# Convolutional FFN: overlapping the last gate/up evacuation of each chunk with the start of the down projection

A Trainium2 kernel in Tile, reviewed for correctness before it was run.

## The reference

~~~python
import jax, jax.numpy as jnp
from jax import lax
import numpy as np
D_MODEL = 2048
BATCH = 1
SEQ = 256
DEPTH = 2
DEC_BATCH = 8
DEC_SEQ = 4
PAST_LEN = 2048
PAGE_SIZE = 128
N_MIXERS = 2
N_ATTN = (DEPTH + 1) // 2
N_CONV = DEPTH // 2
N_HEADS = 16
HEAD_DIM = D_MODEL // N_HEADS
N_KV_HEADS = 4
ROT_DIM = HEAD_DIM // 4
ROPE_THETA = 500000.0
N_IDX_HEADS = 16
IDX_DIM = 64
IDX_ROT_DIM = IDX_DIM // 4
IDX_W_SCALE = (N_IDX_HEADS * IDX_DIM) ** -0.5
TOPK_MAX = 256
Q_BLOCK = 128
CONV_WIDTH = 31
D_FF = 5632
FFN_CONV_WIDTH = 3
LN_EPS = 1e-5
DN_ALPHA = (2 * DEPTH) ** 0.25
DN_BETA = (8 * DEPTH) ** -0.25
Q_COLS = N_HEADS * HEAD_DIM
KV_COLS = N_KV_HEADS * HEAD_DIM
QI_COLS = N_IDX_HEADS * IDX_DIM
IN_COLS = Q_COLS + 2 * KV_COLS + QI_COLS + IDX_DIM + N_IDX_HEADS
kernel_name = 'dsa_conformer_convffn_deepnorm_step'
def layer_norm(x, g, b):
    xf = x.astype(jnp.float32)
    mu = jnp.mean(xf, axis=-1, keepdims=True)
    var = jnp.mean(jnp.square(xf - mu), axis=-1, keepdims=True)
    return ((xf - mu) * lax.rsqrt(var + LN_EPS) * g.astype(jnp.float32) + b.astype(jnp.float32)).astype(x.dtype)
def rope_angles(pos, rot_dim):
    inv = ROPE_THETA ** (-jnp.arange(0, rot_dim, 2, dtype=jnp.float32) / rot_dim)
    ang = pos.astype(jnp.float32)[:, None] * inv[None, :]
    return jnp.cos(ang), jnp.sin(ang)
def apply_partial_rope(x, cos, sin):
    half = cos.shape[-1]
    x1 = x[..., :half].astype(jnp.float32)
    x2 = x[..., half:2 * half].astype(jnp.float32)
    r1 = (x1 * cos - x2 * sin).astype(x.dtype)
    r2 = (x2 * cos + x1 * sin).astype(x.dtype)
    return jnp.concatenate([r1, r2, x[..., 2 * half:]], axis=-1)
def project_attn(x, w_in):
    p = x @ w_in
    lead = x.shape[:-1]
    o1 = Q_COLS
    o2 = o1 + KV_COLS
    o3 = o2 + KV_COLS
    o4 = o3 + QI_COLS
    o5 = o4 + IDX_DIM
    q = p[..., :o1].reshape(*lead, N_HEADS, HEAD_DIM)
    k = p[..., o1:o2].reshape(*lead, N_KV_HEADS, HEAD_DIM)
    v = p[..., o2:o3].reshape(*lead, N_KV_HEADS, HEAD_DIM)
    qi = p[..., o3:o4].reshape(*lead, N_IDX_HEADS, IDX_DIM)
    ki = p[..., o4:o5]
    wi = p[..., o5:]
    return q, k, v, qi, ki, wi
def rope_all(q, k, qi, ki, pos):
    c, s = rope_angles(pos, ROT_DIM)
    ci, si = rope_angles(pos, IDX_ROT_DIM)
    return (apply_partial_rope(q, c[:, None], s[:, None]),
            apply_partial_rope(k, c[:, None], s[:, None]),
            apply_partial_rope(qi, ci[:, None], si[:, None]),
            apply_partial_rope(ki, ci, si))
def index_select(qi, wi, ki, q_pos, key_pos, k_sel):
    dots = jnp.einsum('thd,sd->ths', qi, ki, preferred_element_type=jnp.float32)
    score = jnp.einsum('th,ths->ts', wi.astype(jnp.float32) * IDX_W_SCALE, jax.nn.relu(dots))
    causal = key_pos[None, :] <= q_pos[:, None]
    _, idx = lax.top_k(jnp.where(causal, score, -jnp.inf), k_sel)
    valid = key_pos[idx] <= q_pos[:, None]
    return idx, valid
def attend_selected(q, k_sel, v_sel, valid):
    tq = q.shape[0]
    qg = q.reshape(tq, N_KV_HEADS, N_HEADS // N_KV_HEADS, HEAD_DIM)
    s = jnp.einsum('tngd,tsnd->tngs', qg, k_sel, preferred_element_type=jnp.float32) * (HEAD_DIM ** -0.5)
    s = jnp.where(valid[:, None, None, :], s, -jnp.inf)
    p = jax.nn.softmax(s, axis=-1)
    o = jnp.einsum('tngs,tsnd->tngd', p.astype(v_sel.dtype), v_sel)
    return o.reshape(tq, N_HEADS * HEAD_DIM)
def attn_layer_prompt(x, w_in, w_out):
    B, T, _ = x.shape
    q, k, v, qi, ki, wi = project_attn(x, w_in)
    pos = jnp.arange(T, dtype=jnp.int32)
    q, k, qi, ki = rope_all(q, k, qi, ki, pos)
    k_sel = min(TOPK_MAX, T // 4)
    nb = T // Q_BLOCK
    qb = q.reshape(B * nb, Q_BLOCK, N_HEADS, HEAD_DIM)
    qib = qi.reshape(B * nb, Q_BLOCK, N_IDX_HEADS, IDX_DIM)
    wib = wi.reshape(B * nb, Q_BLOCK, N_IDX_HEADS)
    b_ids = jnp.repeat(jnp.arange(B, dtype=jnp.int32), nb)
    blk_ids = jnp.tile(jnp.arange(nb, dtype=jnp.int32), B)
    def one_block(args):
        q_blk, qi_blk, wi_blk, b, blk = args
        q_pos = blk * Q_BLOCK + jnp.arange(Q_BLOCK, dtype=jnp.int32)
        idx, valid = index_select(qi_blk, wi_blk, ki[b], q_pos, pos, k_sel)
        return attend_selected(q_blk, k[b][idx], v[b][idx], valid)
    o = lax.map(one_block, (qb, qib, wib, b_ids, blk_ids))
    y = o.reshape(B, T, Q_COLS) @ w_out
    return y, k, v, ki
def attn_layer_sample(x, cache_k, cache_v, cache_ki, page_table, w_in, w_out):
    Bd, Tn, _ = x.shape
    q, k, v, qi, ki, wi = project_attn(x, w_in)
    pos_new = PAST_LEN + jnp.arange(Tn, dtype=jnp.int32)
    q, k, qi, ki = rope_all(q, k, qi, ki, pos_new)
    ki_past = cache_ki[page_table].reshape(Bd, PAST_LEN, IDX_DIM)
    ki_all = jnp.concatenate([ki_past, ki], axis=1)
    key_pos = jnp.arange(PAST_LEN + Tn, dtype=jnp.int32)
    k_sel = min(TOPK_MAX, (PAST_LEN + Tn) // 4)
    def one_seq(q_s, qi_s, wi_s, ki_s, k_new, v_new, pages):
        idx, valid = index_select(qi_s, wi_s, ki_s, pos_new, key_pos, k_sel)
        in_past = (idx < PAST_LEN)[..., None, None]
        past_idx = jnp.minimum(idx, PAST_LEN - 1)
        phys = pages[past_idx // PAGE_SIZE]
        off = past_idx % PAGE_SIZE
        new_idx = jnp.clip(idx - PAST_LEN, 0, Tn - 1)
        k_s = jnp.where(in_past, cache_k[phys, off], k_new[new_idx])
        v_s = jnp.where(in_past, cache_v[phys, off], v_new[new_idx])
        return attend_selected(q_s, k_s, v_s, valid)
    o = jax.vmap(one_seq)(q, qi, wi, ki_all, k, v, page_table)
    y = o.reshape(Bd, Tn, Q_COLS) @ w_out
    return y, k, v, ki
def causal_dwconv(x_pad, w, b):
    c = x_pad.shape[-1]
    y = lax.conv_general_dilated(x_pad, w[:, None, :], window_strides=(1,), padding='VALID',
                                 dimension_numbers=('NWC', 'WIO', 'NWC'), feature_group_count=c)
    return y + b
def conformer_conv(x, hist, w_pw1, b_pw1, w_dw, b_dw, ln_g, ln_b, w_pw2, b_pw2):
    a, gate = jnp.split(x @ w_pw1 + b_pw1, 2, axis=-1)
    a = a * jax.nn.sigmoid(gate)
    a_pad = jnp.concatenate([hist, a], axis=1)
    h = jax.nn.silu(layer_norm(causal_dwconv(a_pad, w_dw, b_dw), ln_g, ln_b))
    return h @ w_pw2 + b_pw2, a_pad[:, -(CONV_WIDTH - 1):]
def conv_ffn(x, hist, w_gate, w_up, w_c, b_c, w_down):
    g = x @ w_gate
    g_pad = jnp.concatenate([hist, g], axis=1)
    h = jax.nn.silu(causal_dwconv(g_pad, w_c, b_c)) * (x @ w_up)
    return h @ w_down, g_pad[:, -(FFN_CONV_WIDTH - 1):]
def run_trunk(x, attn_fn, conv_hist, ffn_hist, w_pw1, b_pw1, w_dw, b_dw, ln_conv_g, ln_conv_b,
              w_pw2, b_pw2, w_ffn_gate, w_ffn_up, w_ffn_conv, b_ffn_conv, w_ffn_down,
              ln_mix_g, ln_mix_b, ln_ffn_g, ln_ffn_b):
    ks, vs, kis, convs, ffns = [], [], [], [], []
    for i in range(DEPTH):
        j = i // N_MIXERS
        if i % N_MIXERS == 0:
            m, k, v, ki = attn_fn(j, x)
            ks.append(k)
            vs.append(v)
            kis.append(ki)
        else:
            m, c_state = conformer_conv(x, conv_hist[j], w_pw1[j], b_pw1[j], w_dw[j], b_dw[j],
                                        ln_conv_g[j], ln_conv_b[j], w_pw2[j], b_pw2[j])
            convs.append(c_state)
        x = layer_norm(DN_ALPHA * x + m, ln_mix_g[i], ln_mix_b[i])
        f, g_state = conv_ffn(x, ffn_hist[i], w_ffn_gate[i], w_ffn_up[i], w_ffn_conv[i],
                              b_ffn_conv[i], w_ffn_down[i])
        ffns.append(g_state)
        x = layer_norm(DN_ALPHA * x + f, ln_ffn_g[i], ln_ffn_b[i])
    return x, jnp.stack(ks), jnp.stack(vs), jnp.stack(kis), jnp.stack(convs), jnp.stack(ffns)
def setup_inputs(seed: int = 0) -> dict:
    key = jax.random.key(seed)
    keys = iter(jax.random.split(key, 40))
    def nrm(shape, scale):
        return jax.random.normal(next(keys), shape, jnp.float32) * scale
    n_pages = PAST_LEN // PAGE_SIZE
    n_used = DEC_BATCH * n_pages
    n_pool = n_used + (n_used + 3) // 4
    perm = jax.random.permutation(next(keys), n_pool)
    page_table = perm[:n_used].reshape(DEC_BATCH, n_pages).astype(jnp.int32)
    col_scale = jnp.concatenate([jnp.ones((Q_COLS + KV_COLS,), jnp.float32),
                                 jnp.full((KV_COLS,), DN_BETA, jnp.float32),
                                 jnp.ones((QI_COLS + IDX_DIM + N_IDX_HEADS,), jnp.float32)])
    d = D_MODEL
    return {
        'x_prompt': nrm((BATCH, SEQ, d), 1.0),
        'x_sample': nrm((DEC_BATCH, DEC_SEQ, d), 1.0),
        'cache_k': nrm((N_ATTN, n_pool, PAGE_SIZE, N_KV_HEADS, HEAD_DIM), 1.0),
        'cache_v': nrm((N_ATTN, n_pool, PAGE_SIZE, N_KV_HEADS, HEAD_DIM), DN_BETA),
        'cache_kidx': nrm((N_ATTN, n_pool, PAGE_SIZE, IDX_DIM), 1.0),
        'state_conv': nrm((N_CONV, DEC_BATCH, CONV_WIDTH - 1, d), 0.5),
        'state_ffn': nrm((DEPTH, DEC_BATCH, FFN_CONV_WIDTH - 1, D_FF), 1.0),
        'page_table': page_table,
        'w_attn_in': nrm((N_ATTN, d, IN_COLS), d ** -0.5) * col_scale,
        'w_attn_out': nrm((N_ATTN, Q_COLS, d), DN_BETA * Q_COLS ** -0.5),
        'w_pw1': nrm((N_CONV, d, 2 * d), d ** -0.5),
        'b_pw1': nrm((N_CONV, 2 * d), 0.01),
        'w_dw': nrm((N_CONV, CONV_WIDTH, d), CONV_WIDTH ** -0.5),
        'b_dw': nrm((N_CONV, d), 0.01),
        'ln_conv_g': 1.0 + nrm((N_CONV, d), 0.01),
        'ln_conv_b': nrm((N_CONV, d), 0.01),
        'w_pw2': nrm((N_CONV, d, d), DN_BETA * d ** -0.5),
        'b_pw2': nrm((N_CONV, d), 0.01),
        'w_ffn_gate': nrm((DEPTH, d, D_FF), d ** -0.5),
        'w_ffn_up': nrm((DEPTH, d, D_FF), d ** -0.5),
        'w_ffn_conv': nrm((DEPTH, FFN_CONV_WIDTH, D_FF), FFN_CONV_WIDTH ** -0.5),
        'b_ffn_conv': nrm((DEPTH, D_FF), 0.01),
        'w_ffn_down': nrm((DEPTH, D_FF, d), DN_BETA * D_FF ** -0.5),
        'ln_mix_g': 1.0 + nrm((DEPTH, d), 0.01),
        'ln_mix_b': nrm((DEPTH, d), 0.01),
        'ln_ffn_g': 1.0 + nrm((DEPTH, d), 0.01),
        'ln_ffn_b': nrm((DEPTH, d), 0.01),
    }
def reference(x_prompt, x_sample, cache_k, cache_v, cache_kidx, state_conv, state_ffn, page_table,
              w_attn_in, w_attn_out, w_pw1, b_pw1, w_dw, b_dw, ln_conv_g, ln_conv_b, w_pw2, b_pw2,
              w_ffn_gate, w_ffn_up, w_ffn_conv, b_ffn_conv, w_ffn_down,
              ln_mix_g, ln_mix_b, ln_ffn_g, ln_ffn_b):
    shared = (w_pw1, b_pw1, w_dw, b_dw, ln_conv_g, ln_conv_b, w_pw2, b_pw2,
              w_ffn_gate, w_ffn_up, w_ffn_conv, b_ffn_conv, w_ffn_down,
              ln_mix_g, ln_mix_b, ln_ffn_g, ln_ffn_b)
    bp = x_prompt.shape[0]
    conv_zero = jnp.zeros((N_CONV, bp, CONV_WIDTH - 1, D_MODEL), x_prompt.dtype)
    ffn_zero = jnp.zeros((DEPTH, bp, FFN_CONV_WIDTH - 1, D_FF), x_prompt.dtype)
    y_prompt, k_p, v_p, ki_p, conv_p, ffn_p = run_trunk(
        x_prompt, lambda j, h: attn_layer_prompt(h, w_attn_in[j], w_attn_out[j]),
        conv_zero, ffn_zero, *shared)
    y_sample, k_s, v_s, ki_s, conv_s, ffn_s = run_trunk(
        x_sample, lambda j, h: attn_layer_sample(h, cache_k[j], cache_v[j], cache_kidx[j], page_table,
                                                 w_attn_in[j], w_attn_out[j]),
        state_conv, state_ffn, *shared)
    return (y_prompt, y_sample, k_p, v_p, ki_p, conv_p, ffn_p, k_s, v_s, ki_s, conv_s, ffn_s)
_drawn_inputs = setup_inputs
def setup_inputs(seed=0):
    import zlib
    import numpy as np
    out = dict(_drawn_inputs(seed))
    spreads = {}
    factors = {'cache_k': 3.936,
     'cache_v': 3.109,
     'cache_kidx': 3.313,
     'b_pw1': 17.369,
     'b_dw': 8.0,
     'ln_conv_g': 200.0,
     'ln_conv_b': 200.0,
     'b_pw2': 117.19,
     'b_ffn_conv': 22.87,
     'ln_mix_g': 10.654,
     'ln_mix_b': 11.061,
     'ln_ffn_g': 12.848,
     'ln_ffn_b': 13.472}
    for name, (base, spread) in spreads.items():
        noise = np.random.default_rng([zlib.crc32(name.encode()), seed]).standard_normal(out[name].shape)
        drawn = base * np.exp(spread * noise) if base else spread * noise
        out[name] = __import__('jax').numpy.asarray(drawn.astype(out[name].dtype))
    for name, factor in factors.items():
        out[name] = (out[name] * factor).astype(out[name].dtype)
    return out
~~~

## The kernel before

This version passed the check below.

Parts that the change does not touch are left out, as marked.

~~~python
from contextlib import ExitStack
import numpy as np
import concourse.bass as bass
import concourse.tile as tile
from concourse import mybir
F32 = mybir.dt.float32
F32R = mybir.dt.float32r
BF = mybir.dt.bfloat16
I32 = mybir.dt.int32
I16 = mybir.dt.int16
U16 = mybir.dt.uint16
F16 = mybir.dt.float16
AF = mybir.ActivationFunctionType
OP = mybir.AluOpType
AX = mybir.AxisListType
D = 2048
NT = 16
TP = 256
NS, TS = 8, 4
T = TP + NS * TS
NH, HD, NKV, GQ = 16, 128, 4, 4
NI, ID = 16, 64
PAST, PAGE = 2048, 128
NPG = PAST // PAGE
POOL = 160
FF = 5632
NF = FF // 128
CW = 31
EPS = 1e-5
ALPHA = float(4.0 ** 0.25)
KSEL_P, KSEL_S = 64, 256
SCALE = float(HD ** -0.5)
IDX_W = float((NI * ID) ** -0.5)
NEG = -3.0e38
REPL = -3.3e38
CH = 22
NKVB = 3
FILL = 0.44
NPOOL = 6
CAP = 3.0
SDEL = 6
TOPK = 2.4
DGP = 6.0
NDG = 10
CQ = 287
KXD = (53.0, 4.8)
PRW = (6.0, 14.0, 9.0)
DOT = 0.35
DOTW = 5.0
PEM, NACT = 3, 4
BIS = (1.8, 0.3)
LST = (2.2, 2.2, 2.2, 1.5, 1.2, 0.9, 5.0)
ROPE = 0.5
VLAG = 0.25
PRI = 0.7
RAMP = 2
SUBS, DEEP = 3, 2
CSUM = 13
OUTV = (5, 8, 11, 14)
ALAG = 5
SUBP = (1, 3)
CLAG = (3.2, 5.6, 5.0, 1.0)
LW = (2.0, 1.0, 0.8, 2.0, 1.4, 0.8, 16, 1.2, 1.15)
QC, KC, VC, QIC, KIC = 0, 2048, 2560, 3072, 4096
PV = {}
# ... lines 66 to 72 left out
NPV = _o
CI = {"ci": (0, T), "si": (T, T)}
CO = {}
# ... lines 76 to 81 left out
NCO = _o
# ... lines 83 to 98 left out
class K:
    def __init__(self, ctx, tc, a, o):
# ... lines 101 to 103 left out
        self.base = ctx.enter_context(tc.tile_pool(name="base", bufs=1))
        self.wraw = ctx.enter_context(tc.tile_pool(name="wraw", bufs=5))
        self.wsp = ctx.enter_context(tc.tile_pool(name="wsp", bufs=3))
# ... lines 107 to 110 left out
        self.raw, self.sp = {}, {}
        self.ev, self.bg, self.bg2 = Lane(), Lane(), Lane()
        self.fine = False
        self.norms = Lane()
        self.now = self.vend = 0.0
        self.lanes = [self.ev, self.norms, self.bg, self.bg2]
    def add(self, g):
        g.first = len(self.slabs)
        self.slabs += g.slabs
        return g
    def pump(self, i):
        nc = self.nc
        while True:
            if self.n_dma < min(len(self.slabs), i + self.R) and self.n_dma < self.n_split + self.R:
                s = self.slabs[self.n_dma]
                r = self.wraw.tile([128, 1024], F32, name="raw")
# ... lines 127 to 134 left out
            elif self.n_split < min(self.n_dma, i + self.S):
# ... lines 136 to 142 left out
                wh = self.wsp.tile([128, 1024], F32R, name="wh")
                wl = self.wsp.tile([128, 1024], F32R, name="wl")
# ... lines 145 to 157 left out
    def tick(self, pe, dve):
        self.now += pe
        for lane in self.lanes:
            lane.credit = min(lane.credit + (dve if lane.dve else pe), lane.cap)
            while lane.q and lane.credit > 0:
# ... lines 163 to 166 left out
                except StopIteration:
                    lane.q.pop(0)
    def drain(self, *lanes):
        for lane in lanes:
            while lane.q:
                for _ in lane.q.pop(0):
                    pass
            lane.credit = 0.0
    def gemm_gen(self, g, xin, alloc, ps, hold=False):
        nc = self.nc
        for si, s in enumerate(g.slabs):
# ... lines 178 to 181 left out
            if g.paced and not s.plain:
                if si == 0:
                    ps += [alloc() for _ in g.widths]
                cols = [sum(g.widths[:m]) for m in range(len(g.widths))]
                for kk in range(s.kt):
                    k = s.k0 + kk
                    xh, xl = xin(k)
                    st, sp = k == 0, k == g.nk - 1
                    for m, w in enumerate(g.widths):
                        c = kk * s.C + cols[m]
                        nc.tensor.matmul(ps[m][:w, :T], wh[:, c:c + w], xh, start=st, stop=False)
                        nc.tensor.matmul(ps[m][:w, :T], wl[:, c:c + w], xh, start=False, stop=False)
                    for m, w in enumerate(g.widths):
                        c = kk * s.C + cols[m]
                        nc.tensor.matmul(ps[m][:w, :T], wh[:, c:c + w], xl, start=False, stop=sp)
                    yield len(g.widths) * 0.3675, len(g.widths) * 0.2255
# ... lines 198 to 200 left out
            for m, w in enumerate(g.widths):
                if si == 0:
                    ps.append(alloc())
                out = ps[m][:w, :T + 2 * lead]
                for kk in range(s.kt):
                    k = s.k0 + kk
                    xh, xl = xin(k)
                    c = kk * s.C + off
                    st, sp = k == 0, k == g.nk - 1
                    if s.plain:
# ... lines 211 to 236 left out
class LN:
    H = 4
    def __init__(self, k, pool, pp, x, summed=15, lag=1):
        self.summed = summed
        self.k, self.pool, self.pp, self.x = k, pool, pp, x
        self.s1 = pool.tile([128, T], F32, name="lns1")
        self.s2 = pool.tile([128, T], F32, name="lns2")
        self.c = pool.tile([128, T], F32, name="lnc")
# ... lines 245 to 264 left out
    def shifted(self, j):
        nc = self.k.nc
        sq = self.pool.tile([128, T], F32, name="lnsq", bufs=5)
# ... lines 268 to 299 left out
    def finish(self, norm):
# ... lines 301 to 303 left out
        self.rs = self.pool.tile([128, T], F32, name="lnrs")
        t = self.pool.tile([128, T], F32, name="lnt")
# ... lines 306 to 310 left out
class Norm:
    def __init__(self, ln, g, b, func, hl, out=None, ahead=5):
        self.ln, self.g, self.b, self.func, self.out, self.ahead = ln, g, b, func, out, ahead
        self.xh, self.xl = hl if hl else (None, None)
        self.x = ln.x
        self.subbed = self.step = self.done = 0
# ... lines 317 to 322 left out
    def need(self, j):
        k, nc, x = self.ln.k, self.ln.k.nc, self.ln.x
        split = self.xh is not None
        while self.done <= min(j, NT - 1):
# ... lines 327 to 342 left out
            while self.done < NT and self.done <= i - (1 if i < 3 else DEEP):
# ... lines 344 to 348 left out
                self.done += 1
    def __call__(self, kk):
        self.need(min(kk + self.ahead, 2 * kk + RAMP))
        return self.xh[:, kk, :T], self.xl[:, kk, :T]
class Lead:
    def __init__(self, ln, g, b, z, dst):
# ... lines 355 to 376 left out
    def push(self, lane):
# ... lines 378 to 380 left out
        except StopIteration:
            q.pop(0)
    def __call__(self, kk):
        while self.made <= kk:
            self.push(self.ln.k.ev)
        return self.zh[:, kk], self.zl[:, kk]
    def rest(self):
        ln = self.ln
# ... lines 389 to 394 left out
        rs = ln.pool.tile([128, T], F32, name="lnrs")
        t = ln.pool.tile([128, T], F32, name="lnt")
# ... lines 397 to 439 left out
    def normed(self):
        def xin(kk):
            while self.split <= kk:
                self.push(self.ln.k.norms)
            return self.xh[:, kk, :T], self.xl[:, kk, :T]
        xin.x = self.ln.x
        return xin
    def after(self, ps, out, pool, place):
# ... lines 448 to 450 left out
        def fix():
            for i, p in enumerate(ps):
                c = pool.tile([128, 2], F32, name="fixc", bufs=4)
# ... lines 454 to 462 left out
def trunk(ctx, tc, a, o, stages=9):
# ... lines 464 to 483 left out
    def ffn_groups(l):
        wg, wu, wd = a["w_ffn_gate"][l], a["w_ffn_up"][l], a["w_ffn_down"][l]
        r = []
        for c in range(NF // CH):
            ga = [k.add(Group([(wg, (c * CH + 2 * i) * 128, 256), (wu, (c * CH + 2 * i) * 128, 256)],
                              [128] * 4, NT, 2)) for i in range(CH // 2)]
            wdc = wd[c * CH * 128:(c + 1) * CH * 128, :]
            gb = (halving if c and not l else narrowing)(wdc, CH)
            r.append((ga, gb))
        return r
# ... lines 494 to 503 left out
    k.ones_d = base.tile([128, 128], F32, name="ones_d")
    k.ones_h = base.tile([128, 128], F32, name="ones_h")
    k.eps = base.tile([128, 1], F32, name="eps")
    k.dum = base.tile([128, 1], F32, name="dum")
    xt_d = a["xT"].rearrange("(j p) t -> p j t", p=128)
    def hilo():
        xh = base.tile([128, NT, T + 2], F32R, name="xh")
        xl = base.tile([128, NT, T + 2], F32R, name="xl")
# ... lines 512 to 514 left out
    ap = st.enter_context(tc.tile_pool(name="attn", bufs=1))
    kvA = st.enter_context(tc.tile_pool(name="kvA", bufs=4))
    stP = ExitStack()
    pp = stP.enter_context(tc.tile_pool(name="psA", bufs=1, space=bass.MemoryType.PSUM))
    def pg():
        return pp.tile([128, 512], F32, name="pg", bufs=8)
    pb = pg
    stB = ExitStack()
    sp = stB.enter_context(tc.tile_pool(name="sel", bufs=1))
    bp = stB.enter_context(tc.tile_pool(name="idx", bufs=1))
    xs = base.tile([128, NT, T], F32, name="x")
# ... lines 526 to 537 left out
    tab = bp.tile([128, 128], I32, name="tab")
    pt = a["page_table"]
    pgi = bp.tile([128, 1], I32, name="pgi")
    nc.gpsimd.dma_start(tab, bass.AP(tensor=pt.tensor, offset=pt.offset, ap=[[0, 128], [1, 128]]))
    nc.gpsimd.dma_start(pgi, bass.AP(tensor=pt.tensor, offset=pt.offset, ap=[[1, 128], [1, 1]]))
    coni = bp.tile([128, 2 * T], F32, name="coni")
    con = bp.tile([128, NCO], F32, name="con")
# ... lines 545 to 547 left out
    ident = k.ident = base.tile([128, 128], F32, name="ident")
# ... lines 549 to 565 left out
    kx = [kvA.tile([128, 2, 1024], F32, name="kvt").rearrange("p a b -> p (a b)") for _ in range(4)]
    pgq = bp.tile([128, 4], I32, name="pgq")
# ... lines 568 to 583 left out
    kxl.append(load_kx())
    xin = lambda kk: (xh[:, kk, :T], xl[:, kk, :T])
    SHUF_Q = [i ^ 16 for i in range(32)]
    SHUF_I = [i ^ 8 if i < 16 else i for i in range(32)]
    R = bp.tile([128, 4, T], F32, name="rsh")
# ... lines 589 to 599 left out
    def rope_qi(gi):
        for c0, n in ((TP, T - TP), (0, TP)):
            wide = lambda v: cc(v)[:, None, c0:c0 + n].to_broadcast([128, 4, n])
            yield from rope(qi[:, 4 * gi:4 * gi + 4, c0:c0 + n], R[:, :, c0:c0 + n], wide("ci"), wide("si"), SHUF_I,
                            lambda: turned.append(gi) if c0 else None, n * 0.0105)
            if c0 and gi:
                sample_queries()
    def evac_rope(n, ps, dst, post):
# ... lines 608 to 612 left out
        def turn():
# ... lines 614 to 624 left out
            post()
        k.ev.append(turn())
    qi = bp.tile([128, 8, T], F32, name="qi")
    ki = bp.tile([128, T], F32, name="ki")
    kiw = bp.tile([128, T], F32, name="kiw")
    ps = k.gemm(g_idx[0], xin, pg)
    nc.scalar.activation(kiw[:80], ps[0][:80, :T], AF.Copy)
    def post_ki():
        nc.vector.tensor_copy(ki[0:64], kiw[0:64])
        nc.vector.tensor_copy(ki[64:128], kiw[0:64])
        nc.gpsimd.dma_start(o["kidx"], ki[0:64])
    k.ev.append(rope(kiw[0:64], R[0:64, 0], cc("ci", 0, 64), cc("si", 0, 64), SHUF_I, post_ki))
    kvt = {"pos": 0, "done": 0, "cap": 4}
    RING = 4 + NKVB + 4
    def kv_load(done):
        kvt["done"] += done
        while kvt["pos"] < min(kvt["done"] + kvt["cap"], NS * TS):
            t = kvt["pos"]
            i = t % RING
            if i < 4:
                g = kvA.tile([128, 2, 1024], F32, name="kvt")
            elif i in (7, 8, 9):
                g = kvt["B"].tile([128, 2, 1024], F32, name="kvt")
# ... lines 648 to 655 left out
    mbS = ap.tile([128, KSEL_S + 32], BF, name="mbS")
    pm = ap.tile([128, 2, TP], BF, name="pm")
    selB = ap.tile([128, NS, 128], BF, name="selB")
    idxS = ap.tile([128, 64], I32, name="idxS")
    pause = ap.tile([128, 256], mybir.dt.int8, name="pause")
    identN = ap.tile([128, 128], BF, name="identN")
    dots_done = []
    iot = sp.tile([128, 512], F32, name="iot")
    qb = bp.tile([128, 4, 128], F32, name="qiblk")
    S = sp.tile([128, W1], F32, name="S", tag="w", bufs=3)
    zer = sp.tile([128, W1], I16, name="zer")
    bones = sp.tile([128, 128], F16, name="bones")
    lower = sp.tile([128, 128], F16, name="lower")
    code = sp.tile([128, 512], F32, name="code")
    powi = sp.tile([128, 8], I32, name="powi")
    eq = sp.tile([128, W1], I16, name="eq")
    def word(n):
        return sp.tile([128, 1], F32, name=n, bufs=2)
    def prepare():
# ... lines 675 to 685 left out
        tb = sp.tile([128, NS, 4], F32, name="tb")
# ... lines 687 to 689 left out
        pgs = sp.tile([128, 4], F32, name="pgs")
# ... lines 691 to 698 left out
    kn = bp.tile([128, 4, TS], F32, name="kn")
# ... lines 700 to 708 left out
    def sample_index():
# ... lines 710 to 714 left out
        ws = bp.tile([128, 4, 32], F32, name="wsel")
# ... lines 716 to 724 left out
        for pr in range(4):
# ... lines 726 to 728 left out
            for i in range(4):
                p = pb()
                nc.tensor.matmul(p[:, :512], qb[:, pr], kx[pr][:, 512 * i:512 * i + 512], start=True, stop=True)
                rl = bp.tile([128, 512], F32, name="rls", bufs=3) if i else \
                    bp.tile([128, 512], F32, name="rlx", tag="xst", bufs=2)
# ... lines 734 to 741 left out
        rn = bp.tile([128, 16], F32, name="rn")
# ... lines 743 to 757 left out
        W = sp.tile([128, W1], F32, name="W", tag="w", bufs=3)
        lof = sp.tile([128, W1], F32, name="lof", tag="w", bufs=3)
# ... lines 760 to 773 left out
        for src, last in ((hi, 1.0), (W, 2.0 ** -16)):
            while step >= last:
                cnt = sp.tile([128, 3], F16, name="cnt3", tag="cnt", bufs=2)
# ... lines 777 to 782 left out
                for i in range(2):
                    c = plus(f"c{i + 1}", (i + 1) * step)
                    scr = sp.tile([128, W1], I16, name="scr", bufs=2)
# ... lines 786 to 792 left out
                fl = sp.tile([128, 3], I16, name="fl3", bufs=1)
# ... lines 794 to 805 left out
        gt = sp.tile([128, W1], I16, name="gt")
        cnt = sp.tile([128, 3], F16, name="cnt", bufs=2)[:, :1]
        nc.vector.tensor_scalar(gt, W, thr, 0.0, op0=OP.is_gt, op1=OP.add, accum_out=cnt)
        ce = sp.tile([128, 1], F16, name="ce")
# ... lines 810 to 814 left out
        need = sp.tile([128, 1], F32, name="need")
        both = sp.tile([128, 1], F32, name="both")
# ... lines 817 to 819 left out
        rank = sp.tile([128, W1], I16, name="scr", bufs=2)
# ... lines 821 to 825 left out
        new = sp.tile([128, TS], BF, name="new")
# ... lines 827 to 832 left out
        r = sp.tile([128, 512], I16, name="scr", bufs=2)
        nc.vector.tensor_tensor_scan(r, gt[:, :512], zer[:, :512], -1.0, OP.add, OP.add)
        cnt = sp.tile([128, 3], F16, name="cnt", bufs=2)[:, :1]
# ... lines 836 to 838 left out
        f = sp.tile([128, 512], F32, name="f", tag="w", bufs=3)
        nc.vector.scalar_tensor_tensor(f, r, -32768.0, code, op0=OP.mult, op1=OP.add)
        x_ = sp.tile([128, 512], I32, name="x_", tag="w", bufs=3)
        nc.vector.tensor_tensor(x_, f, gt[:, :512], op=OP.mult)
        num = sp.tile([128, 1], F32, name="num")
# ... lines 844 to 847 left out
        m = sp.tile([128, 512], I32, name="m_", tag="w", bufs=3)
# ... lines 849 to 858 left out
        tot = sp.tile([128, 2], F32, name="tot")
        nc.vector.tensor_copy(tot, p[:, :2])
        nc.vector.tensor_scalar(mbS[96:128, :KSEL_S], iot[96:128, :KSEL_S], tot[96:128, 0:1], None, op0=OP.is_ge)
        oi = sp.tile([128, 1], I32, name="oi")
        nc.vector.tensor_copy(oi, tot[:, 1:2])
        ob = sp.tile([128, 8], I32, name="ob")
        nc.vector.tensor_tensor(ob, powi, oi[:, 0:1].to_broadcast([128, 8]), op=OP.bitwise_and)
        xi = sp.tile([128, KSEL_S], I32, name="xi", tag="w", bufs=3)
        nc.vector.tensor_scalar(xi, x_[:, :KSEL_S], 32767, None, op0=OP.bitwise_and)
        sl = sp.tile([128, 128 + KSEL_S], F32, name="slot", tag="w", bufs=3)
# ... lines 869 to 887 left out
    wt = bp.tile([128, 32], F32, name="wtok")
    acc = [bp.tile([128, 128 * (tt + 1)], F32, name=f"pacc{tt}") for tt in range(2)]
    def prompt_index(half):
        yield PRW[1 + half]
        while k.ev.q:
            yield 0.4
        prev = None
        for u in [(0, 0, 4), (0, 1, 4), (1, 0, 2), (1, 1, 2), (1, 4, 2), (1, 5, 2), None]:
            if u:
# ... lines 897 to 904 left out
                rl = bp.tile([128, 512], F32, name="rl", bufs=2)
# ... lines 906 to 924 left out
        for tt in range(2):
# ... lines 926 to 930 left out
            for r in range(KSEL_P // 8):
                m8 = bp.tile([128, 8], F32, name="m8", bufs=2)
# ... lines 933 to 952 left out
    kT = ap.tile([128, NKV, T], F32, name="kT")
    vt = ap.tile([128, 2, 512], F32, name="vt")
    vs = ap.tile([32, 512], F32, name="vs")
    qn = ap.tile([128, NKV, NS * TS, GQ], F32, name="qn")
    ps = k.gemm(g_k, xin, pg)
    evac_rope(0, ps, [kT[:, m] for m in range(4)],
              lambda: nc.sync.dma_start(o["k"].rearrange("(j p) t -> p j t", p=128), kT))
    for gi in range(2):
        ps = k.gemm(g_idx[gi + 1], xin, pg)
        for m in range(4):
            nc.scalar.activation(qi[:, 4 * gi + m], ps[m][:, :T], AF.Copy)
        k.ev.append(rope_qi(gi))
        pl_.append(prompt_index(gi))
    k.bg.append(sample_index())
    q = base.tile([128, NT, T], F32, name="x")
    def post_q(h):
        return lambda: nc.scalar.activation(qn[:, h], q[:, 4 * h:4 * h + 4, TP:].rearrange("p g t -> p t g"), AF.Copy)
    for gi in range(4):
        ps = k.gemm(g_q[gi], xin, pg)
        evac_rope(2 * gi + 2, ps, [q[:, 4 * gi + m] for m in range(4)], post_q(gi))
    vT = bp.tile([128, 8, T], F32, name="qi")
# ... lines 974 to 985 left out
    for gi in range(2):
# ... lines 987 to 992 left out
        if gi:
            k.drain(k.ev, k.bg2, kxl, pl_, k.bg)
        pl_.append(turn_v(gi))
    k.drain(pl_)
    nc.sync.dma_start(o["v"][:TP].rearrange("(a p) c -> p a c", p=128), vt)
    nc.sync.dma_start(o["v"][TP:], vs)
# ... lines 999 to 1004 left out
    cp = stC.enter_context(tc.tile_pool(name="att", bufs=2))
    kvB = stC.enter_context(tc.tile_pool(name="kvB", bufs=NKVB))
    pp = stC.enter_context(tc.tile_pool(name="psC", bufs=1, space=bass.MemoryType.PSUM))
    def bank(n, bufs):
        return pp.tile([128, 512], F32, name=n, bufs=bufs)
    ot = q
    qz = [cp.tile([128, TS, NKV, 16], F32, name=f"qz{i}", bufs=1) for i in range(2)]
    PTz = [cp.tile([128, 2, TS, NKV, 16], F32, name=f"PTz{i}", bufs=1) for i in range(2)]
# ... lines 1013 to 1017 left out
    kvt["B2"], kvt["cap"] = [base.tile([128, 2, 2, 1024], F32, name="kvx", tag=n) for n in ("xh", "xl")], RING
    kv_load(0)
    def filler():
# ... lines 1021 to 1027 left out
        def qk(n, part):
# ... lines 1029 to 1031 left out
            if part == 0:
                P = cp.tile([128, 4, nk], F32, name="P")
                sm = cp.tile([128, 4], F32, name="sm")
# ... lines 1035 to 1037 left out
            mx = cp.tile([128, 4], F32, name="mx")
# ... lines 1039 to 1049 left out
        def turn(n, c):
            P = probs[n][0]
# ... lines 1052 to 1054 left out
            PT = cp.tile([128, 2 * T], F32, name="PT", bufs=2)[:, :512]
# ... lines 1056 to 1067 left out
        N = len(units)
# ... lines 1069 to 1087 left out
    KT, SC = {}, {}
    def keys(t):
        kt = cp.tile([128, NKV, KSEL_S], F32, name="KT", bufs=2)
# ... lines 1091 to 1116 left out
    def values(b):
        p = SC.pop(b)
        P = cp.tile([128, KSEL_S + 32], F32, name="Ps")
        mx = cp.tile([128, 1], F32, name="mxs")
        sm = cp.tile([128, 1], F32, name="sms")
# ... lines 1122 to 1133 left out
        zn = cp.tile([32, 128], F32, name="zn")
# ... lines 1135 to 1158 left out
        os_ = cp.tile([128, 128], F32, name="os")
# ... lines 1160 to 1202 left out
    for _ in fl:
        pass
    oh, ol = hilo()
    def split_o():
# ... lines 1207 to 1212 left out
    psB = ctx.enter_context(tc.tile_pool(name="psB", bufs=8, space=bass.MemoryType.PSUM))
    pp = lambda: psB.tile([128, 512], F32, name="pt")
    rp = ctx.enter_context(tc.tile_pool(name="rest", bufs=1))
    x = base.tile([128, NT, T], F32, name="x")
    nc.gpsimd.dma_start(x, xt_d)
    k.pv = rp.tile([128, NPV], F32, name="pvec")
    nc.gpsimd.dma_start(k.pv, a["pvec"])
    class Mix:
        def __init__(self, scaled, bias=None):
            self.scaled, self.bias = scaled, bias
            self.ln = LN(k, rp, pp, x)
        def evac(self, j0, ps):
            ln = self.ln
            for m in range(len(ps)):
                j = j0 + m
                if j < ln.H and not self.scaled:
                    nc.vector.scalar_tensor_tensor(x[:, j], x[:, j], ALPHA, ps[m][:, :T], op0=OP.mult, op1=OP.add)
                else:
                    nc.vector.tensor_tensor(x[:, j], x[:, j], ps[m][:, :T], op=OP.add)
                if j < ln.H:
                    ln.first(j)
                else:
                    ln.shifted(j)
                yield 1.5
            if j0 + m < NT - 1 and not ln.lead:
                ln.stats()
            if j0 == 0:
                yield from ln.center()
                for j in range(ln.H, NT):
                    if self.scaled:
                        nc.vector.tensor_tensor(x[:, j], x[:, j], ln.c, op=OP.subtract)
                    else:
                        nc.vector.scalar_tensor_tensor(x[:, j], x[:, j], ALPHA, ln.c, op0=OP.mult, op1=OP.subtract)
                    yield 1.2
                ln.table()
        def scale(self):
            self.scaled = True
            for _ in range(SDEL):
                yield 2.9
            for j in range(NT):
                nc.scalar.activation(x[:, j], x[:, j], AF.Identity, bias=k.par(self.bias, j), scale=ALPHA)
                yield 0.7
        def run(self, groups, xin, lead=None):
            j0 = 0
            for gi, g in enumerate(groups):
                if gi == 0 and self.bias:
                    k.ev.append(self.scale())
                if lead and gi == len(groups) - 1:
                    self.ln.banks()
                ps = k.gemm(g, xin, pp)
                if gi >= 2:
                    k.drain(k.ev)
                if gi == 0 and lead:
                    lead = lead(self.ln)
                k.ev.append(self.evac(j0, ps))
                j0 += len(ps)
            if lead:
                k.norms.append(lead.rest())
                return lead
            k.drain(k.ev)
        def norm(self, g, b, out=None):
            n = Norm(self.ln, g, b, AF.Identity, None if out is not None else hilo(), out)
            self.ln.finish(n)
            n.need(1 if out is None else NT)
            return n
    sth = rp.tile([128, NF, 16], F32, name="sth")
    sto = rp.tile([128, NF, 18], F32, name="sto")
    h0 = []
    def h_tiles(fp):
        return [fp.tile([128, CH, T], F32R, name=n_) for n_ in ("hh", "hl")]
    def slot(jl):
        return (jl + CH - 2) % CH
    def ffn(l, groups, xin, lead=None):
        nc.sync.dma_start(sth, a["stT"][l].rearrange("(j p) c -> p j c", p=128))
        wc, bc = f"w_c{l}", f"b_c{l}"
        def evac_a(c, gi, ps, hh, hl):
            for m in range(2):
                pg_, bg_ = ps[m] if type(ps[m]) is tuple else (ps[m], None)
                u, bu = ps[2 + m] if type(ps[m]) is tuple else (ps[2 + m], None)
                copy = dict(func=AF.Copy) if bg_ is None else dict(func=AF.Identity, bias=bg_)
                j = c * CH + 2 * gi + m
                jl = slot(2 * gi + m)
                gp = fp.tile([128, 306], F32, name="gpad", bufs=3)
                gs = gp[:, 258:].rearrange("p (s w) -> p s w", w=6)
                nc.gpsimd.memset(gp[:, 0:2], 0.0)
                nc.gpsimd.tensor_copy(gs[:, :, 0:2], sth[:, j].rearrange("p (s w) -> p s w", w=2))
                nc.scalar.activation(gp[:, 2:258], pg_[:, :TP], **copy)
                nc.scalar.activation(gs[:, :, 2:6], pg_[:, TP:T].rearrange("p (s w) -> p s w", w=4), **copy)
                y = fp.tile([128, 304], F32, name="y", bufs=3)
                w = k.par(wc, 3 * j, 3)
                nc.vector.tensor_scalar(y[:, :304], gp[:, 0:304], w[:, 0:1], None, op0=OP.mult)
                nc.vector.scalar_tensor_tensor(y[:, :304], gp[:, 1:305], w[:, 1:2], y[:, :304], op0=OP.mult, op1=OP.add)
                nc.vector.scalar_tensor_tensor(y[:, :304], gp[:, 2:306], w[:, 2:3], y[:, :304], op0=OP.mult, op1=OP.add)
                nc.gpsimd.tensor_copy(sto[:, j, 0:2], gp[:, 256:258])
                nc.gpsimd.tensor_copy(sto[:, j, 2:18].rearrange("p (s w) -> p s w", w=2), gs[:, :, 4:6])
                yield
                s = fp.tile([128, 306], F32, name="s", bufs=3)
                nc.scalar.activation(s[:, :304], y[:, :304], AF.Silu, bias=k.par(bc, j))
                h = fp.tile([128, T], F32, name="h", bufs=3)
                def times(o_, u_, s_):
                    if bu is None:
                        nc.vector.tensor_tensor(o_, s_, u_, op=OP.mult)
                    else:
                        nc.vector.scalar_tensor_tensor(o_, u_, bu, s_, op0=OP.add, op1=OP.mult)
                times(h[:, :TP], u[:, :TP], s[:, :TP])
                times(h[:, TP:].rearrange("p (s w) -> p s w", w=4), u[:, TP:T].rearrange("p (s w) -> p s w", w=4),
                      s[:, 258:].rearrange("p (s w) -> p s w", w=6)[:, :, 0:4])
                k.split_x(hh[:, jl], hl[:, jl], h)
                yield
        for c, (ga, gb) in enumerate(groups):
            if c:
                hh, hl = h_tiles(fp)
            else:
                hh, hl = h0
            for gi, g in enumerate(ga):
                lead_ = isinstance(xin, Lead)
                ps = k.gemm(g, xin, pp)
                if lead_:
                    src = []
                    fx = xin.after(ps, src, fp, lambda i: fp.tile([128, 306 if i < 2 else T], F32, name="sh"[i // 2], bufs=3)[:, :T])
                    ps = src
                k.drain(k.ev)
                if lead_:
                    k.ev.append(fx)
                    if gi:
                        xin = xin.normed()
                k.ev.append(evac_a(c, gi, ps, hh, hl))
            k.drain(k.ev)
            hin = lambda kk: (hh[:, slot(kk)], hl[:, slot(kk)])
            if c == 0:
                def evac_b(j0, ps):
                    for m in range(len(ps)):
                        j = j0 + m
                        nc.vector.scalar_tensor_tensor(x[:, j], x[:, j], ALPHA, ps[m][:, :T], op0=OP.mult, op1=OP.add)
                        yield
                j0 = 0
                for g in gb:
                    ps = k.gemm(g, hin, pp)
                    k.drain(k.ev)
                    k.ev.append(evac_b(j0, ps))
                    j0 += len(ps)
            else:
                nc.gpsimd.dma_start(o["ffn"][l].rearrange("(j p) c -> p j c", p=128), sto)
                mix = Mix(True)
                return mix.run(gb, hin, lead) or mix
    def leader(g, b, z, dst):
        return lambda ln: Lead(ln, g, b, z(), dst)
    def z_tiles():
        h0[:] = h_tiles(fp)
        return [h.rearrange("p a b -> p (a b)")[:, :NT * (T + 2)].rearrange("p (j t) -> p j t", t=T + 2) for h in h0]
    sh = ExitStack()
    hp = sh.enter_context(tc.tile_pool(name="hist", bufs=1))
    hist = hp.tile([128, NT, NS, CW - 1 + TS], F32, name="hist")
    past = hp.tile([128, NT, NS * TS], F32, name="past")
    def history():
        def sums(j, s_, pr):
            pv_ = past[:, j, s_ * TS:(s_ + 4) * TS].rearrange("p (s t) -> p s t", t=TS)
            nc.vector.tensor_reduce(pv_, pr, axis=AX.X, op=OP.add)
            if s_:
                nc.scalar.activation(past[:, j], past[:, j], AF.Identity, bias=k.par("b_dw", j))
        src = a["scT"].rearrange("p (j s w) -> p j s w", j=NT, s=NS)
        yield 60.0
        for j in range(0, NT, 4):
            nc.gpsimd.dma_start(hist[:, j:j + 4], src[:, j:j + 4])
            yield 10.0
        late = None
        for j in range(NT):
            w = k.par("w_dw", j * CW, CW)
            for s_ in range(0, NS, 4):
                b_ = hist[:, j, s_:s_ + 4]
                win_ = bass.AP(tensor=b_.tensor, offset=b_.offset,
                               ap=[list(b_.ap[0]), [CW - 1 + TS, 4], [1, TS], [1, CW]])
                wb = bass.AP(tensor=w.tensor, offset=w.offset, ap=[list(w.ap[0]), [0, 4], [0, TS], [1, CW]])
                pr = fp.tile([128, 4, TS, CW], F32, name="pr", bufs=2)
                nc.gpsimd.tensor_tensor(pr, win_, wb, op=OP.mult)
                yield 9.0
                if late:
                    sums(*late)
                late = j, s_, pr
        yield 5.0
        sums(*late)
    sf = ExitStack()
    fp = sf.enter_context(tc.tile_pool(name="ffn0", bufs=1))
    xin = Mix(False).run(g_out, lambda kk: (oh[:, kk, :T], ol[:, kk, :T]),
                         leader("ln_mix_g0", "ln_mix_b0", z_tiles, hilo))
    k.bg.append(history())
    z = []
    def own():
        z[:] = hilo()
        return z
    xin = ffn(0, g_f0, xin, leader("ln_ffn_g0", "ln_ffn_b0", own, lambda: z))
    k.drain(k.bg)
    sf.close()
    sf = ExitStack()
    fp = sf.enter_context(tc.tile_pool(name="conf", bufs=1))
    cy = fp.tile([128, NT, T], F32, name="cy")
    last = NT - 1
    lpad = fp.tile([128, 286], F32, name="lpad")
    diag = fp.tile([128, NDG, 128], F32, name="diag")
    nident = fp.tile([128, 128], F32, name="nident")
    spread = tc.dram_tile([last * 128, CQ], F32, name="spread")
    zero = fp.tile([128, last, CW], F32, name="zero")
    tapm = fp.tile([128, 32], F32, name="tapm")
    wdq = fp.tile([128, NT * 32], F32, name="wdq")
    pads = {}
    def ready():
        nc.gpsimd.memset(zero, 0.0)
        nc.gpsimd.memset(lpad[:, 0:30], 0.0)
        nc.gpsimd.dma_start(tapm, a["consts"][:, CO["tapm"][0]:CO["tapm"][0] + 32])
        nc.gpsimd.dma_start(wdq, a["w_dq"])
        nc.gpsimd.dma_start(spread.rearrange("(j p) u -> p j u", p=128)[:, :, :CW], zero)
    def glu(js, ps):
        n = len(js)
        for m, j in enumerate(js):
            if j == last:
                t = lpad[:, 30:]
            else:
                pads[j] = fp.tile([128, 286], F32, name="apad", bufs=4)
                nc.gpsimd.memset(pads[j][:, 0:30], 0.0)
                t = pads[j][:, 30:]
            sg = fp.tile([128, T], F32, name="sg", bufs=2)
            pa, pg_, ba, bg_ = ps[m], ps[n + m], k.par("b_pw1", j), k.par("b_pw1", 16 + j)
            if type(pa) is tuple:
                for (_, w_), b_ in ((pa, ba), (pg_, bg_)):
                    nc.gpsimd.tensor_tensor(w_, w_, b_, op=OP.add)
                (pa, ba), (pg_, bg_) = pa, pg_
            nc.scalar.activation(sg, pg_[:, :T], AF.Sigmoid, bias=bg_)
            nc.vector.scalar_tensor_tensor(t, pa[:, :TP], ba, sg[:, :TP], op0=OP.add, op1=OP.mult)
            nc.vector.scalar_tensor_tensor(hist[:, j, :, CW - 1:], pa[:, TP:T].rearrange("p (s w) -> p s w", w=4),
                                           ba, sg[:, TP:].rearrange("p (s w) -> p s w", w=4),
                                           op0=OP.add, op1=OP.mult)
            yield 0.7
    def diags():
        nc.scalar.activation(nident, k.ident, AF.Copy, scale=-1.0)
        yield DGP
        for q_ in range(NDG):
            nc.scalar.activation(diag[:, q_], k.ident, AF.Copy, scale=k.par("w_dw", last * CW + q_))
            yield DGP
    dlane = Lane()
    k.lanes.append(dlane)
    def samples(j, d):
        sv = cy[:, j, TP:].rearrange("p (s t) -> p s t", t=TS)[:, :, d:]
        prev = past[:, j].rearrange("p (s t) -> p s t", t=TS) if d == 0 else sv
        nc.vector.scalar_tensor_tensor(sv, hist[:, j, :, CW - 1:CW - 1 + TS - d], k.par("w_dw", j * CW + CW - 1 - d),
                                       prev, op0=OP.mult, op1=OP.add)
    spreads = {}
    def spread_out(j):
# ... lines 1460 to 1465 left out
        dg = fp.tile([128, 4, nm, 32], F32, name="dg", bufs=2)
        wq = wdq[:, 32 * j:32 * j + 32].rearrange("p (i m) -> p i m", m=8)[:, :, PEM:]
        nc.gpsimd.tensor_tensor(dg, wq[:, :, :, None].to_broadcast([128, 4, nm, 32]),
                                tapm[:, None, None, :].to_broadcast([128, 4, nm, 32]), op=OP.mult)
        tap = lambda q_: (k.par("w_dw", j * CW + q_), pad[:, q_:q_ + TP])
        pl = fp.tile([128, TP], F32, name="ac", bufs=2)
        for q_ in range(NACT):
# ... lines 1473 to 1475 left out
            else:
                d_ = fp.tile([128, TP], F32, name="ad", bufs=3)
# ... lines 1478 to 1483 left out
        xt = fp.tile([128, 4, 284 - 4 * PEM], F32, name="xt", bufs=3)
# ... lines 1485 to 1518 left out
    def conv_last():
        j = last
        k.drain(dlane)
        npl = NPOOL
        pl = fp.tile([128, 2, TP], F32, name="pl")
        for q_ in range(NDG, NDG + npl, 2):
            first = q_ == NDG
            d_ = pl if first else fp.tile([128, 2, TP], F32, name="tp", bufs=2)
# ... lines 1527 to 1554 left out
        k.pump(g_pw1[-1].first + len(g_pw1[-1].slabs) - 1)
    k.bg.cap, k.bg2.after = CAP, k.ev
    ready()
    dlane.append(diags())
    tailp = fp.tile([128, NT, CW - 1], F32, name="tailp")
    for gi, g in enumerate(g_pw1):
        js = [2 * gi, 2 * gi + 1] if gi < 2 else [gi + 2]
        ps = k.gemm(g, xin, pp, g is g_pw1[-1])
        k.drain(k.ev)
        if gi == 0:
            src = []
            k.ev.append(xin.after(ps, src, fp, lambda i: cy[:, NT - 4 + i]))
            xin, ps = xin.normed(), src
        if gi == 0:
            lnc = LN(k, rp, pp, cy, CSUM, 2)
        k.ev.append(glu(js, ps))
        if js[-1] < last:
            for j in js:
                k.bg2.append(spread_out(j))
                k.bg.append(conv(j))
    k.drain(k.bg2, k.bg, k.ev)
    conv_last()
    k.bg.cap, k.bg2.after = 3.0, None
# ... lines 1578 to 1582 left out
    def z_next():
# ... lines 1584 to 1587 left out
        fp = sf.enter_context(tc.tile_pool(name="ffn1", bufs=1))
# ... lines 1589 to 1593 left out
def _consts():
# ... lines 1595 to 1607 left out
    pos = np.concatenate([np.arange(TP), np.tile(PAST + np.arange(TS), NS)]).astype(f)
# ... lines 1609 to 1613 left out
    put("cq", np.tile(np.concatenate([cs, cs]), (4, 1)))
    put("sq", np.tile(np.concatenate([-sn, sn]), (4, 1)))
    cs, sn = angles(16)
    ci = np.concatenate([np.tile(np.concatenate([cs, cs, np.ones((48, T), f)]), (2, 1)),
                         np.tile(np.concatenate([-sn, sn, np.zeros((48, T), f)]), (2, 1))], axis=1)
# ... lines 1619 to 1623 left out
    put("seg", np.tile(-float(PAGE) * np.arange(4, dtype=f), (128, 1)))
    put("pow", np.tile(2.0 ** np.arange(8), (128, 1)).astype(f))
# ... lines 1626 to 1628 left out
def _layout(inp):
# ... lines 1630 to 1645 left out
    cols = {}
    fm = lambda v: v.reshape(-1, 128).T
    for n in ("b_pw1", "b_dw", "ln_conv_g", "ln_conv_b", "b_pw2"):
        cols[n] = fm(g[n][0])
# ... lines 1650 to 1662 left out
_OUT = {"y": (D, T), "k": (512, T), "v": (T, 512), "kidx": (ID, T), "conv_p": (128, NT * (CW - 1)), "conv": (128, NT * NS * (CW - 1 + TS)), "ffn": (2, FF, 18)}
def build(a):
    import concourse.bacc as bacc
    nc = bacc.Bacc("TRN2", target_bir_lowering=False, num_devices=1)
    ins = {n: nc.dram_tensor(n, v.shape, mybir.dt.from_np(v.dtype), kind="ExternalInput").ap() for n, v in a.items()}
    outs = {n: nc.dram_tensor("out_" + n, s, F32, kind="ExternalOutput").ap() for n, s in _OUT.items()}
# ... lines 1669 to 1672 left out
def _unlayout(r):
    c = np.ascontiguousarray
    t = lambda v: (v[:, :TP].T, v[:, TP:].T)
    yp, ys = t(r["y"])
    kp, ks = t(r["k"])
# ... lines 1678 to 1694 left out
~~~

## The change

At the end of each FFN chunk, the kernel used to finish all gate/up evacuation before it started the down projection, which left TensorE waiting. This version leaves the last `evac_a` generator in the `k.ev` lane, so its vector and scalar work interleaves with the first down-projection matmuls. The new `hin` runs that generator to its end only when the contraction reaches the last two hidden blocks, the only ones the generator produces. The hidden slots, PSUM tiles and weight stream stay as they were.

~~~diff
--- before.py
+++ after.py
@@ -1335,11 +1335,15 @@
                 if lead_:
                     k.ev.append(fx)
                     if gi:
                         xin = xin.normed()
-                k.ev.append(evac_a(c, gi, ps, hh, hl))
-            k.drain(k.ev)
-            hin = lambda kk: (hh[:, slot(kk)], hl[:, slot(kk)])
+                tail = evac_a(c, gi, ps, hh, hl)
+                k.ev.append(tail)
+            def hin(kk, hh=hh, hl=hl, tail=tail):
+                if kk >= CH - 2:
+                    for _ in tail:
+                        pass
+                return hh[:, slot(kk)], hl[:, slot(kk)]
             if c == 0:
                 def evac_b(j0, ps):
                     for m in range(len(ps)):
                         j = j0 + m
~~~

## The check

The check is the build for the chip, then a run in the instruction-level simulator with its race detector on. The run must end, and the outputs must be finite and agree with the reference within bounds. The ways it can end:

A. it passes
B. a data race: two accesses to the same memory (SBUF, PSUM or DRAM) that nothing orders, a PSUM bank conflict among them
C. a semaphore race: a wait that different increments can meet, or an increment or clear that is not ordered with a wait and can change what the wait sees
D. deadlock or hang: instructions wait on each other for ever, whether the build finds the cycle, the simulator stops, or the run times out
E. NaN or inf turns up in an output or on the way
F. wrong values: finite, but they differ from the reference by more than the check allows
G. a read of memory that was never written or still holds another tile's data, or an access out of bounds
H. the build refuses the kernel: no space, an operand or instruction that the hardware rules do not allow, or a check of the builder such as low-precision accumulation
I. the chip stops the program with an error

## The review, before the run

**hh/hl, writer `evac_a`, reader the `gb` matmuls.** `CH` is 22, so `ga` has 11 groups. Group gi writes logical blocks 2·gi and 2·gi+1 through `slot`. The last group (gi=10) makes blocks 20 and 21, in slots 18 and 19.

`hin` exhausts `tail` at `kk >= CH - 2`, which is 20. That happens before the matmul on that block is issued, so the write precedes the read in the traced order. Blocks 0 to 19 were finished by the `k.drain(k.ev)` that precedes the append. Safe.

**Generator handling.** `hin` runs from the gemm, not from inside `tail`, so `tail` is never re-entered. Once exhausted, it raises `StopIteration` at the next `tick` and is popped, and `drain` simply passes over it. The default arguments bind this chunk's `hh`, `hl` and `tail`. `fp` is still the same open pool. Safe.

**Lane order.** `fx` is appended only for the groups that start with a `Lead` input, gi 0 and 1. By gi=10 `tail` is alone in `k.ev`. The first down-projection gemm reaches kk=21, so `tail` is complete before `evac_b` or `Mix.evac` is queued. Safe.

**PSUM.** `psB` has 8 one-bank tiles. The tail holds 4 until its reads are done. A wider first `gb` group would have to wait for those reads, which run on other engines. The `ga` groups already overlap 4 banks with 4. Low risk of deadlock.

**gpad, y, s, h (bufs=3).** Same code and same order within the generator. Tile orders slot reuse.

**c=1 tiles.** The new `hh`/`hl` wait for chunk 0's matmul reads, all traced earlier. Safe.

**sto, the side output.** This place deserves the least trust. `evac_a` does not only make h. It also fills the state output:
`nc.gpsimd.tensor_copy(sto[:, j, 0:2], gp[:, 256:258])` and the matching copy into `sto[:, j, 2:18]`.

The reader is in the `else` branch for c=1:
`nc.gpsimd.dma_start(o["ffn"][l].rearrange("(j p) c -> p j c", p=128), sto)`.
It is traced before `Mix(True)` and before any down-projection gemm.

In the old code the removed `k.drain(k.ev)` stood between the two. Now `k.ev.append(tail)` is followed, with no `tick` and no `hin` call, by this DMA. Even a first step taken early would cover only m=0, because each m yields twice.

For c=1 and gi=10, j is 22+20=42 and 43. The DMA reads all 44 blocks of `sto`, and blocks 42 and 43 have no earlier writer in layer 0. That is 2·18 floats on each of 128 partitions, feeding rows 5376 to 5631 of `o["ffn"][0]`.

Tile cannot repair this. Dependencies follow the order of the code, so the tail's later copies become a write-after-read that waits for the DMA. The accesses are ordered, in the wrong direction, so no race is reported.

What the DMA finds: `sto` lives in `rp`, opened after the selection and attention pools have been used. Its space is therefore very likely reused SBUF whose bytes still belong to an earlier tile. The simulator refuses such a read. If the bytes were never written, they hold NaN. If the stale read were allowed, layer 0's last 256 channels of FFN state would be wrong.

In layer 1 the same DMA would send layer 0's late values for blocks 42 and 43, finite but wrong. Layer 0 comes first.

**c=0.** No DMA of `sto` is issued there, and `k.drain(k.ev)` follows the first gemm. Safe.

**Numerics.** Main-path arithmetic is unchanged. `y` and the other outputs should be unaffected, since h is complete before use.

Moving the `sto` DMA after the first down-projection gemm, or running out `tail` before it in the c=1 branch, would restore the order.

Chances: A 3%, B 2%, C 0.5%, D 2%, E 17%, F 11%, G 63%, H 1%, I 0.5%.

Forecast: G.

## The result

The version read memory that it had not written, or went out of bounds.

~~~text
RuntimeError: Attempt to read data for sbuf tensor sto_4783 (id: 621) accessed memory that's potentially conflicting with
  - vt_268 (line 954, 
~~~

## The repair

A later version passed the same check. Against the failing version:

~~~diff
--- before.py
+++ after.py
@@ -1313,36 +1313,41 @@
                     if bu is None:
                         nc.vector.tensor_tensor(o_, s_, u_, op=OP.mult)
                     else:
                         nc.vector.scalar_tensor_tensor(o_, u_, bu, s_, op0=OP.add, op1=OP.mult)
                 times(h[:, :TP], u[:, :TP], s[:, :TP])
                 times(h[:, TP:].rearrange("p (s w) -> p s w", w=4), u[:, TP:T].rearrange("p (s w) -> p s w", w=4),
                       s[:, 258:].rearrange("p (s w) -> p s w", w=6)[:, :, 0:4])
                 k.split_x(hh[:, jl], hl[:, jl], h)
                 yield
+        def ended(steps):
+            yield from steps
+            nc.gpsimd.dma_start(o["ffn"][l].rearrange("(j p) c -> p j c", p=128), sto)
         for c, (ga, gb) in enumerate(groups):
             if c:
                 hh, hl = h_tiles(fp)
             else:
                 hh, hl = h0
             for gi, g in enumerate(ga):
                 lead_ = isinstance(xin, Lead)
                 ps = k.gemm(g, xin, pp)
                 if lead_:
                     src = []
                     fx = xin.after(ps, src, fp, lambda i: fp.tile([128, 306 if i < 2 else T], F32, name="sh"[i // 2], bufs=3)[:, :T])
                     ps = src
                 k.drain(k.ev)
                 if lead_:
                     k.ev.append(fx)
                     if gi:
                         xin = xin.normed()
                 tail = evac_a(c, gi, ps, hh, hl)
+                if g is groups[-1][0][-1]:
+                    tail = ended(tail)
                 k.ev.append(tail)
             def hin(kk, hh=hh, hl=hl, tail=tail):
                 if kk >= CH - 2:
                     for _ in tail:
                         pass
                 return hh[:, slot(kk)], hl[:, slot(kk)]
             if c == 0:
                 def evac_b(j0, ps):
                     for m in range(len(ps)):
@@ -1350,19 +1355,18 @@
                         nc.vector.scalar_tensor_tensor(x[:, j], x[:, j], ALPHA, ps[m][:, :T], op0=OP.mult, op1=OP.add)
                         yield
                 j0 = 0
                 for g in gb:
                     ps = k.gemm(g, hin, pp)
                     k.drain(k.ev)
                     k.ev.append(evac_b(j0, ps))
                     j0 += len(ps)
             else:
-                nc.gpsimd.dma_start(o["ffn"][l].rearrange("(j p) c -> p j c", p=128), sto)
                 mix = Mix(True)
                 return mix.run(gb, hin, lead) or mix
     def leader(g, b, z, dst):
         return lambda ln: Lead(ln, g, b, z(), dst)
     def z_tiles():
         h0[:] = h_tiles(fp)
         return [h.rearrange("p a b -> p (a b)")[:, :NT * (T + 2)].rearrange("p (j t) -> p j t", t=T + 2) for h in h0]
     sh = ExitStack()
     hp = sh.enter_context(tc.tile_pool(name="hist", bufs=1))
~~~

## Which parts matter

Each of these was run through the same check:

- only the part of the repair at lines 1322 to 1322 (from `for c, (ga, gb) in enumerate(groups):`) of the failing version: read memory that it had not written, or went out of bounds, as before
- only the part of the repair at lines 1359 to 1359 (from `nc.gpsimd.dma_start(o["ffn"][l].rearrange("(j p) c -> p j c", p=128), `) of the failing version: produced NaN or inf ("output 0 (1, 256, 2048): relative error 2.607e-06 (under 2e-2 is asked for); farthest at (0, 155, 554): -15.112500190734863 for -15.112688064575195 / output 1 (8, 4, 2048): relative error 2.914e-06 (under 2e-2 is asked for); farthest at (0, 3, 1092): -31.821470260620117 for -31.8212890625 / output 2 (1, 1, 256, 4, 128): relative error 4.422e-07 (under 2e-2 is asked for); farthest at (0, 0, 224, 3, 113): -1.0211271047592163 for -1.0211299657821655")
- the repair without its part at lines 1340 to 1340 (from `k.ev.append(tail)`) of the failing version: produced NaN or inf ("output 0 (1, 256, 2048): relative error 2.607e-06 (under 2e-2 is asked for); farthest at (0, 155, 554): -15.112500190734863 for -15.112688064575195 / output 1 (8, 4, 2048): relative error 2.914e-06 (under 2e-2 is asked for); farthest at (0, 3, 1092): -31.821470260620117 for -31.8212890625 / output 2 (1, 1, 256, 4, 128): relative error 4.422e-07 (under 2e-2 is asked for); farthest at (0, 0, 224, 3, 113): -1.0211271047592163 for -1.0211299657821655")
- the repair without its part at lines 1359 to 1359 (from `nc.gpsimd.dma_start(o["ffn"][l].rearrange("(j p) c -> p j c", p=128), `) of the failing version: read memory that it had not written, or went out of bounds, as before

## Why

The fault is the removal of one `k.drain(k.ev)`. It ordered more than the hidden blocks that `hin` now protects.

`evac_a` has two products. One is the pair `hh[:, jl]`, `hl[:, jl]`, which the down projection reads. The other is the FFN state, written by `nc.gpsimd.tensor_copy(sto[:, j, 0:2], gp[:, 256:258])` and the copy into `sto[:, j, 2:18]`. The state is read by `nc.gpsimd.dma_start(o["ffn"][l].rearrange("(j p) c -> p j c", p=128), sto)` in the `else` branch, at c=1.

The order of events at c=1 is as follows.

1. `CH` is 22, so `ga` has 11 groups. At gi=10 the drain finishes the group before it.
2. `k.ev.append(tail)` then queues the last generator. No printed line runs a step of it there; the class `Lane` is left out.
3. `hin` is only defined, not called, and no `tick` intervenes.
4. The DMA of the whole `sto` is traced.
5. Only afterwards, inside `mix.run`, do ticks or `hin` at `kk >= CH - 2` run `tail`.

For gi=10, j = 22 + 20 + m, which is 42 and 43. `sto` has 44 · 18 floats, or 3168 bytes, per partition. When the DMA is traced, bytes 3024 to 3167 have no earlier writer in layer 0.

Tile takes dependencies from code order. It therefore makes the later copies wait for the DMA, and no race arises.

The bytes still belong to an older tile. The tool names `sto_4783` as the tensor read and `vt_268 (line 954, ` as the earlier owner. `vt` is a tile of the attention pool `ap`. The message does not print the layer. In layer 1 layer 0's tail would already have filled every block, so the refusal fits layer 0.

The repair wraps the last group's generator. `ended(steps)` runs `yield from steps` and only then issues the DMA. The test `g is groups[-1][0][-1]` selects the last gate/up group of c=1, and the early DMA is deleted. Whoever exhausts `tail`, a tick or `hin`, now traces the DMA after all the `sto` copies. This is a cure: the data are complete when they are read, and the full repair passes.

The part runs separate the pieces.

- The definition of `ended` alone changes nothing: same refusal.
- Deleting the early DMA alone removes the refusal but gives NaN or inf. No printed line then writes `o["ffn"]`. The three outputs that the text prints are within bounds.
- The definition and the deletion without the wrapping give the same NaN or inf.
- The definition and the wrapping with the early DMA left in place give the refusal again.

So the early DMA is the faulty read. The other two pieces put back a store in its proper place.

The code of `hin`, which runs out `tail` at the last two blocks, stays unchanged in the passing version, so the overlap with the down projection is not by itself the fault.

The evidence does not settle which bytes the checker met first, since the message is cut. It also does not print which output held the NaN in the part runs.

## On a chip

Probably yes: in layer 0 the DMA would store leftover SBUF bytes as the FFN state of rows 5376 to 5631, and in layer 1 it would store layer 0's values there, with no race to catch it. This rests on the code's order and on the way Tile derives dependencies; no chip run is shown.

## The review in hindsight

The forecast and the cause were both right. The deciding step was to list everything `evac_a` writes, not only what `hin` guards: "`evac_a` does not only make h. It also fills the state output". The review then found the reader of `sto` and asked what was traced between the append and that reader. It counted j to 42 and 43 and saw that Tile would turn the late copies into writes after the read, which ruled out a race.

The choice of G rested on `sto` probably lying in reused space. The message confirms this by naming `vt`, a tile of the attention pool.

Of its two suggested remedies, neither was run as written. The actual repair instead ties the DMA to the end of the generator.

## What to carry to other kernels

When a drain is removed to let a deferred producer overlap the next stage, list every buffer the producer writes and find the first reader of each. Guarding the main operand does not guard a side output such as a state store. Tile orders accesses as the code issues them, so a store traced ahead of the generator steps that fill its source reads old bytes, and that order gives a race detector nothing to report. Here, chaining the store to the end of the last producer restored the order and left the generator deferred. Where the same is done elsewhere, check that every other producer of the stored buffer has been traced by then and that the last generator is run to its end.
